# Regrouping the head token chunks from four to three, with 640 raw columns, and reordering the work around them

A Trainium2 kernel in Tile, reviewed for correctness before it was run.

## The reference

~~~python
import math
import jax, jax.numpy as jnp
from jax import lax
import numpy as np
D_MODEL = 1024
BATCH = 1
SEQ = 1024
DEPTH = 1
DEC_BATCH = 8
DEC_SEQ = 8
PAST_LEN = 8192
PAGE_SIZE = 128
N_MEM = 256
D_A = 384
D_B = 384
N_XHEADS = 4
XHEAD_DIM = 64
D_X = N_XHEADS * XHEAD_DIM
D_MIX = D_A + D_B + D_X
CONV_A = 3
CONV_B = 31
SPLIT_SIZES = (D_A, D_A, D_A, D_A, D_B, D_B, D_B, D_X, D_X)
D_IN = 4 * D_A + 3 * D_B + 2 * D_X
EPS = 1e-6
kernel_name = "hybrid_shortconv_conformer_memxattn_step"
def rmsnorm(x, g):
    xf = x.astype(jnp.float32)
    out = xf * lax.rsqrt(jnp.mean(xf * xf, axis=-1, keepdims=True) + EPS)
    return (out * g.astype(jnp.float32)).astype(x.dtype)
def layernorm(x, g, b):
    xf = x.astype(jnp.float32)
    mu = jnp.mean(xf, axis=-1, keepdims=True)
    xc = xf - mu
    out = xc * lax.rsqrt(jnp.mean(xc * xc, axis=-1, keepdims=True) + EPS)
    return (out * g.astype(jnp.float32) + b.astype(jnp.float32)).astype(x.dtype)
def causal_dwconv(ctx, x, w, b):
    k = w.shape[0]
    xp = jnp.concatenate([ctx, x], axis=1)
    y = lax.conv_general_dilated(
        xp, w[:, None, :].astype(xp.dtype), window_strides=(1,), padding='VALID',
        dimension_numbers=('NWC', 'WIO', 'NWC'), feature_group_count=x.shape[-1])
    return y + b, xp[:, xp.shape[1] - (k - 1):]
def mem_kv(mem, g_mem, w_mk, w_mv):
    m = rmsnorm(mem, g_mem)
    bsz = mem.shape[0]
    k = (m @ w_mk).reshape(bsz, N_MEM, N_XHEADS, XHEAD_DIM)
    v = (m @ w_mv).reshape(bsz, N_MEM, N_XHEADS, XHEAD_DIM)
    return k, v
def cross_attn(q, k, v):
    scores = jnp.einsum('bshd,bmhd->bhsm', q, k).astype(jnp.float32) * (XHEAD_DIM ** -0.5)
    p = jax.nn.softmax(scores, axis=-1).astype(v.dtype)
    out = jnp.einsum('bhsm,bmhd->bshd', p, v)
    return out.reshape(q.shape[0], q.shape[1], D_X)
def mixer_layer(x, ctx_a, ctx_b, mk, mv, g_norm, w_in, w_conv_a, b_conv_a,
                w_conv_b, b_conv_b, ln_g, ln_b, w_out):
    bsz, slen, _ = x.shape
    h = rmsnorm(x, g_norm)
    proj = h @ w_in
    parts = []
    off = 0
    for sz in SPLIT_SIZES:
        parts.append(proj[..., off:off + sz])
        off += sz
    bg_a, cg_a, v_a, z_a, a_b, g_b, z_b, q_x, z_x = parts
    conv_a, new_ctx_a = causal_dwconv(ctx_a, cg_a * v_a, w_conv_a, b_conv_a)
    out_a = bg_a * conv_a * jax.nn.silu(z_a)
    u_b = a_b * jax.nn.sigmoid(g_b)
    conv_b, new_ctx_b = causal_dwconv(ctx_b, u_b, w_conv_b, b_conv_b)
    out_b = jax.nn.silu(layernorm(conv_b, ln_g, ln_b)) * jax.nn.silu(z_b)
    q = q_x.reshape(bsz, slen, N_XHEADS, XHEAD_DIM)
    out_x = cross_attn(q, mk, mv) * jax.nn.silu(z_x)
    mixed = jnp.concatenate([out_a, out_b, out_x], axis=-1)
    return x + mixed @ w_out, new_ctx_a, new_ctx_b
def setup_inputs(seed: int = 0) -> dict:
    key = jax.random.key(seed)
    ks = jax.random.split(key, 24)
    f32 = jnp.float32
    nrm = lambda k, shape, s: jax.random.normal(k, shape, f32) * s
    return {
        "x_prompt": nrm(ks[0], (BATCH, SEQ, D_MODEL), 1.0),
        "x_sample": nrm(ks[1], (DEC_BATCH, DEC_SEQ, D_MODEL), 1.0),
        "state_conv_a": nrm(ks[2], (DEPTH, DEC_BATCH, CONV_A - 1, D_A), 1.0),
        "state_conv_b": nrm(ks[3], (DEPTH, DEC_BATCH, CONV_B - 1, D_B), 0.5),
        "cache_mem_k": nrm(ks[4], (DEPTH, DEC_BATCH, N_MEM, N_XHEADS, XHEAD_DIM), 1.0),
        "cache_mem_v": nrm(ks[5], (DEPTH, DEC_BATCH, N_MEM, N_XHEADS, XHEAD_DIM), 1.0),
        "mem_prompt": nrm(ks[6], (BATCH, N_MEM, D_MODEL), 1.0),
        "g_norm": 1.0 + nrm(ks[7], (DEPTH, D_MODEL), 0.02),
        "w_in": nrm(ks[8], (DEPTH, D_MODEL, D_IN), D_MODEL ** -0.5),
        "w_conv_a": nrm(ks[9], (DEPTH, CONV_A, D_A), CONV_A ** -0.5),
        "b_conv_a": nrm(ks[10], (DEPTH, D_A), 0.01),
        "w_conv_b": nrm(ks[11], (DEPTH, CONV_B, D_B), CONV_B ** -0.5),
        "b_conv_b": nrm(ks[12], (DEPTH, D_B), 0.01),
        "ln_g": 1.0 + nrm(ks[13], (DEPTH, D_B), 0.02),
        "ln_b": nrm(ks[14], (DEPTH, D_B), 0.01),
        "w_out": nrm(ks[15], (DEPTH, D_MIX, D_MODEL), D_MIX ** -0.5),
        "g_mem": 1.0 + nrm(ks[16], (DEPTH, D_MODEL), 0.02),
        "w_mem_k": nrm(ks[17], (DEPTH, D_MODEL, D_X), D_MODEL ** -0.5),
        "w_mem_v": nrm(ks[18], (DEPTH, D_MODEL, D_X), D_MODEL ** -0.5),
        "g_final": 1.0 + nrm(ks[19], (D_MODEL,), 0.02),
    }
def reference(x_prompt, x_sample, state_conv_a, state_conv_b, cache_mem_k, cache_mem_v,
              mem_prompt, g_norm, w_in, w_conv_a, b_conv_a, w_conv_b, b_conv_b,
              ln_g, ln_b, w_out, g_mem, w_mem_k, w_mem_v, g_final):
    yp, ys = x_prompt, x_sample
    bsz = x_prompt.shape[0]
    pa_list, pb_list, pk_list, pv_list, sa_list, sb_list = [], [], [], [], [], []
    for l in range(DEPTH):
        params = (g_norm[l], w_in[l], w_conv_a[l], b_conv_a[l], w_conv_b[l], b_conv_b[l],
                  ln_g[l], ln_b[l], w_out[l])
        mk_p, mv_p = mem_kv(mem_prompt, g_mem[l], w_mem_k[l], w_mem_v[l])
        ctx0_a = jnp.zeros((bsz, CONV_A - 1, D_A), yp.dtype)
        ctx0_b = jnp.zeros((bsz, CONV_B - 1, D_B), yp.dtype)
        yp, pa, pb = mixer_layer(yp, ctx0_a, ctx0_b, mk_p, mv_p, *params)
        ys, sa, sb = mixer_layer(ys, state_conv_a[l], state_conv_b[l],
                                 cache_mem_k[l], cache_mem_v[l], *params)
        pa_list.append(pa); pb_list.append(pb); pk_list.append(mk_p); pv_list.append(mv_p)
        sa_list.append(sa); sb_list.append(sb)
    y_prompt = rmsnorm(yp, g_final)
    y_sample = rmsnorm(ys, g_final)
    return (y_prompt, y_sample,
            jnp.stack(pa_list), jnp.stack(pb_list), jnp.stack(pk_list), jnp.stack(pv_list),
            jnp.stack(sa_list), jnp.stack(sb_list))
_first_inputs = setup_inputs
def setup_inputs(seed=0):
    import zlib
    import numpy as np
    out = dict(_first_inputs(seed))
    spreads = {}
    factors = {'b_conv_a': 109.007,
     'b_conv_b': 8.0,
     'ln_g': 81.419,
     'ln_b': 154.649,
     'g_mem': 23.548,
     'g_final': 22.63,
     'cache_mem_k': 5.137,
     'cache_mem_v': 4.243,
     'state_conv_a': 2.947}
    for name, (base, spread) in spreads.items():
        noise = np.random.default_rng([zlib.crc32(name.encode()), seed]).standard_normal(out[name].shape)
        drawn = base * np.exp(spread * noise) if base else spread * noise
        out[name] = __import__('jax').numpy.asarray(drawn.astype(out[name].dtype))
    for name, factor in factors.items():
        out[name] = (out[name] * factor).astype(out[name].dtype)
    return out
_narrow_inputs = setup_inputs
def setup_inputs(seed=0):
    out = dict(_narrow_inputs(seed))
    wider = {'state_conv_a': 3.38, 'b_conv_a': 3.37, 'ln_g': 3.38, 'ln_b': 3.39, 'g_final': 3.18}
    for name, times in wider.items():
        mean = out[name].mean()
        out[name] = (mean + times * (out[name] - mean)).astype(out[name].dtype)
    return out
_drawn_inputs = setup_inputs
def setup_inputs(seed=0):
    import zlib
    import numpy as np
    out = dict(_drawn_inputs(seed))
    spreads = {}
    factors = {}
    for name, (base, spread) in spreads.items():
        noise = np.random.default_rng([zlib.crc32(name.encode()), seed]).standard_normal(out[name].shape)
        drawn = base * np.exp(spread * noise) if base else spread * noise
        out[name] = __import__('jax').numpy.asarray(drawn.astype(out[name].dtype))
    for name, factor in factors.items():
        out[name] = (out[name] * factor).astype(out[name].dtype)
    return out
~~~

## The kernel before

This version passed the check below.

Parts that the change does not touch are left out, as marked.

~~~python
from collections import deque
from contextlib import ExitStack
import concourse.bass as bass
import concourse.tile as tile
from concourse import mybir
from concourse._compat import with_exitstack
from concourse.masks import make_identity
F32 = mybir.dt.float32
F32R = mybir.dt.float32r
AF = mybir.ActivationFunctionType
ALU = mybir.AluOpType
AX = mybir.AxisListType
D = 1024
KT = 8
SEQ = 1024
NB = 8
NS = 64
NT = SEQ + NS
NMEM = 256
EPS = 1e-6
SCALE = 0.125
NBIG = 45
A0, A1, A2, A3, A4, A5 = 2, 9, 5, 3, 3, 1
S0, S1, S2, S3 = 4, 7, 6, 2
L0, L1, L2 = 1, 3, 2
T1, T2, T3 = 2, 2, 3
TAPPRI = 100
WARM = 8
HEAD = [(0, 256), (256, 256), (512, 256), (768, 320)]
REST = [(0, 384), (384, 384), (768, 320)]
NHEAD = 4
RAW = 512
@with_exitstack
def hybrid_trunk_kernel(
    ctx: ExitStack,
    tc: tile.TileContext,
    x_prompt, x_sample, state_conv_a, state_conv_b, cache_mem_k, cache_mem_v, mem_prompt,
    g_norm, w_in, w_conv_a, b_conv_a, w_conv_b, b_conv_b, ln_g, ln_b, w_out, g_mem,
    w_mem_k, w_mem_v, g_final,
    y_prompt, y_sample, nca_p, ncb_p, nmk, nmv, nca_s, ncb_s,
):
    nc = tc.nc
    S, G, T = nc.scalar, nc.gpsimd, nc.tensor
    last_v = [None]
    class Vector:
        def __getattr__(self, op):
            f = getattr(nc.vector, op)
            def call(*a, **k):
                r = f(*a, **k)
                last_v[0] = r.ins
                return r
            return call
    V = Vector()
    cst = ctx.enter_context(tc.tile_pool(name="cst", bufs=1))
    sml = ctx.enter_context(tc.tile_pool(name="sml", bufs=3))
    big = ctx.enter_context(tc.tile_pool(name="big", bufs=NBIG))
    mmp = ctx.enter_context(tc.tile_pool(name="mmp", bufs=4, space=bass.MemoryType.PSUM))
    sdp = ctx.enter_context(tc.tile_pool(name="sdp", bufs=4, space=bass.MemoryType.PSUM))
# ... lines 59 to 62 left out
    def B(s, dt=F32, cols=NT):
        return big.tile([128, cols], dt, tag="b", name=nm(s))
    def SD():
        return sdp.tile([128, 512], F32, tag="s", name=nm("sd"))
    def MM():
        return mmp.tile([128, 512], F32, tag="m", name=nm("mm"))
    def SM(s, cols):
        return sml.tile([128, cols], F32, tag=f"{s}{cols}", name=nm(s))
# ... lines 71 to 75 left out
    def mm3(out, lhs, rhs, n, first, last):
        mm(out, lhs[0], rhs[0], first, last, max(n / 2.4, 107))
    def tr(out, in_, n):
        T.transpose(out, in_, ident[:n, :n])
        pe_t[0] += 107
    def dv(ns):
# ... lines 82 to 89 left out
    def taps_per(n):
        return 3 if n < NHEAD else T1 if n < 11 else T2 if n < 13 else T3
    def side():
        if steps:
            f = steps.popleft()
            if f is not None:
                f()
    def mk(f, *a):
        return lambda: f(*a)
    def flush_steps():
        while steps:
            side()
    epst = cst.tile([128, 1], F32, name="epst")
    warm = cst.tile([128, 1], F32, name="warm")
    ident = cst.tile([128, 128], F32, name="ident")
    identr = cst.tile([128, 128], F32R, name="identr")
    graw = cst.tile([8, 128], F32, name="graw")
    gT = cst.tile([128, 16], F32, name="gT")
    prm = [cst.tile([128, 54], F32, name=f"prm{j}") for j in range(3)]
    u_s = [cst.tile([128, 334], F32, name=f"us{j}") for j in range(3)]
    s_s = [cst.tile([128, 82], F32, name=f"ss{j}") for j in range(3)]
    qblk = cst.tile([128, 2, NB, 32], F32, name="qblk")
    gf = [None]
    def rstd_chain(ss, n, mean_n, rows=128):
        y = SM("y", n)
        S.activation(y[:rows], ss, AF.Sqrt, bias=epst[:rows], scale=1.0 / mean_n)
        v = SM("v", n)
        V.tensor_scalar(v[:rows], ss, 1.0 / mean_n, EPS, ALU.mult, ALU.add)
        y0 = SM("y0", n)
        V.reciprocal(y0[:rows], y[:rows])
        t = SM("t", n)
        V.tensor_tensor(t[:rows], y0[:rows], v[:rows], ALU.mult)
        t2 = SM("t2", n)
        V.tensor_tensor(t2[:rows], t[:rows], y0[:rows], ALU.mult)
        t3 = SM("t3", n)
        V.tensor_scalar(t3[:rows], t2[:rows], -0.5, 1.5, ALU.mult, ALU.add)
        dv(800)
        return y0, t3
    hh = [None] * KT
    hl = [None] * KT
    xt = [None] * 9
    xrows = [128] * 8 + [64]
    xcols = [i * 128 for i in range(9)]
    groups = [[0, 1], [2, 3], [4, 5], [6, 7, 8]]
    def x_src(i):
        return x_prompt[0, i * 128:(i + 1) * 128, :] if i < 8 else x_sample.rearrange("b t d -> (b t) d")
    def x_load(i):
        xt[i] = xt[i] or B("x", cols=D)
        if xrows[i] < 128:
            G.memset(xt[i][xrows[i]:], 0.0)
        nc.sync.dma_start(xt[i][:xrows[i]], x_src(i))
    class Norm:
        def __init__(self, ts, rows):
            self.ts, self.rows, self.n = ts, rows, len(ts)
            self.ss = SM("ss", self.n)
            if min(rows) < 128:
                G.memset(self.ss, 1.0)
        def square(self, i):
            r = self.rows[i]
            junk = B("junk", cols=D)
            S.activation(junk[:r], self.ts[i][:r], AF.Square, accum_out=self.ss[:r, i:i + 1])
        def square_v(self, i):
            junk = B("junk", cols=D)
            V.tensor_tensor_reduce(
                junk, self.ts[i], self.ts[i], 1.0, 0.0, ALU.mult, ALU.add, self.ss[:, i:i + 1]
            )
            dv(1130)
        def chain(self):
            self.y0, self.t3 = rstd_chain(self.ss, self.n, D)
        def factor(self):
            self.f = SM("f", self.n)
            V.tensor_tensor(self.f, self.y0, self.t3, ALU.mult)
        def scale_act(self, i):
            r, t = self.rows[i], self.ts[i]
            S.activation(t[:r], t[:r], AF.Copy, scale=self.f[:r, i:i + 1])
        def scale(self, i, eng=None):
            r, t = self.rows[i], self.ts[i]
            (eng or V).tensor_scalar(t[:r], t[:r], self.y0[:r, i:i + 1], self.t3[:r, i:i + 1], ALU.mult, ALU.mult)
            if eng is None:
                dv(660)
    def x_half(i, h, q):
        if h == 0:
            xt[i] = B("x", cols=D)
        q.dma_start(xt[i][:, h * 512:h * 512 + 512], x_src(i)[:, h * 512:h * 512 + 512])
    def rescale(k):
        a, b = hh[k][:, :RAW], hl[k][:, :RAW]
        t = B("t", cols=RAW)
        V.tensor_tensor(t, a.bitcast(F32), b.bitcast(F32), ALU.add)
        V.tensor_tensor(t, t, rrow[0][:, RAW:], ALU.mult)
        S.copy(a, t)
        V.tensor_sub(b, t, a.bitcast(F32))
        dv(1900)
    def gm_T():
        ps = SD()
        T.transpose(ps[:, 0:8], graw, ident[:8, :8])
        V.tensor_copy(gT[:, 8:16], ps[:, 0:8])
    def x_T(c, k):
        x_ev(c, k, x_tr(c, k))
    def x_tr(c, k):
        off, n = HEAD[c]
        ps = SD()
        for i in groups[c]:
            o = xcols[i] - off
            tr(ps[:, o:o + 128], xt[i][:, k * 128:(k + 1) * 128], 128)
        return ps
    def x_ev(c, k, ps):
        x_ev_hi(c, k, ps)
        x_ev_lo(c, k, ps)
    def x_ev_hi(c, k, ps):
        off, n = HEAD[c]
        S.activation(hh[k][:, off:off + n], ps[:, :n], AF.Copy, scale=gT[:, k:k + 1])
    def x_ev_lo(c, k, ps):
        off, n = HEAD[c]
        V.scalar_tensor_tensor(
            hl[k][:, off:off + n], ps[:, :n], gT[:, k:k + 1],
# ... lines 205 to 216 left out
    NCT = len(order)
# ... lines 218 to 226 left out
    def hw_hi(k, copy):
# ... lines 228 to 230 left out
        c0 = (k % 2) * 512
        for a in (range(c0, c0 + 512, 256) if k == 0 else ()):
            copy(hwh[0][:, a:a + 256], hrw[0][:, a:a + 256])
        if k:
# ... lines 235 to 238 left out
    def w_block(n, k, lo):
        if n < NHEAD:
            o = (k % 2) * 512 + n * 128
            return (hwl if lo else hwh)[k // 2][:, o:o + 128]
        return (wlo if lo else whi)[n][:, k * 128:(k + 1) * 128]
    def w_load(n):
        if n >= NCT:
# ... lines 246 to 248 left out
        nc.sync.dma_start(
            raw[n].rearrange("p (k c) -> p k c", k=KT),
            w_in[0, :, c0:c0 + 128].rearrange("(k p) c -> p k c", p=128),
        )
# ... lines 253 to 261 left out
    def w_lo(n):
        for a in (0, 512):
            V.tensor_sub(wlo[n][:, a:a + 512], raw[n][:, a:a + 512], whi[n][:, a:a + 512].bitcast(F32))
            dv(602)
    def w_split(n, half):
        if n >= NCT:
            return
# ... lines 269 to 277 left out
    def queue_taps(j):
        w = prm[j][:, W31:W31 + 31]
        def tap(k):
# ... lines 281 to 284 left out
            if k == 0:
                V.tensor_scalar(acc, src, w[:, 0:1], prm[j][:, BB:BB + 1], ALU.mult, ALU.add)
            else:
                V.scalar_tensor_tensor(acc, src, w[:, k:k + 1], acc, ALU.mult, ALU.add)
            dv(1200)
        reds = []
        def products(k0, nk):
            pr = B("prod", cols=D)
            p3 = pr[:, :nk * NS].rearrange("p (k i) -> p k i", i=NS)
            for k in range(nk):
                src = u_s[j][:, (k0 + k) * NB:(k0 + k) * NB + NS]
                S.activation(p3[:, k, :], src, AF.Copy, scale=w[:, k0 + k:k0 + k + 1])
            r = sml.tile([128, NS], F32, tag="red", name=nm("red"), bufs=2)
            V.reduce_sum(r, pr[:, :nk * NS].rearrange("p (k i) -> p i k", i=NS), axis=AX.X)
            dv(1000)
            reds.append(r)
        def total():
            V.scalar_tensor_tensor(
                tb(accB[j][:, SEQ:]), reds[0].rearrange("p (t b) -> p t b", b=NB), prm[j][:, BB:BB + 1],
                reds[1].rearrange("p (t b) -> p t b", b=NB), ALU.add, ALU.add,
            )
            dv(200)
        for k in range(31):
            taps.append(mk(tap, k))
            if k == 10:
                taps.append(mk(products, 0, 16))
            if k == 20:
                taps.append(mk(products, 16, 15))
        taps.append(total)
    sig = [None] * 3
    s_p = [None] * 3
    cgt = [None]
    tA = [None] * 3
    Q = [None] * 4
    aO = [None] * 2
    mh, ml = [None] * KT, [None] * KT
    ms = [None]
    def chunks(n):
        return HEAD if n < NHEAD else REST
    def pieces(ch):
        off, n = ch
        np_ = min(off + n, SEQ) - off
        return off, n, np_, n - np_
    rawc, rrow = [False], [None]
    def take(dst, ps, off, n):
        if rawc[0]:
            V.tensor_tensor(dst, ps[:, :n], rrow[0][:, RAW + off:RAW + off + n], ALU.mult)
            dv(n / 0.96 + 70)
        else:
            S.copy(dst, ps[:, :n])
    def us_new(j):
        return u_s[j][:, 240:304].rearrange("p (t b) -> p t b", b=NB)
    def ev_a(c, ps, j):
        off, n, p, s = pieces(c)
        if c[0] == 0:
            u_p[j] = B("u")
            G.memset(u_p[j][:, 0:30], 0.0)
        take(u_p[j][:, 30 + off:30 + off + p], ps, off, p)
        if s:
            S.copy(us_new(j), tb(ps[:, p:n]))
    def ev_g(c, ps, j):
        off, n, p, s = pieces(c)
        if c[0] == 0:
            sig[j] = B("sig")
        if j == 0:
            take(sig[j][:, off:off + n], ps, off, n)
            if s:
                S.activation(sig[0], sig[0], AF.Sigmoid)
                V.tensor_tensor(u_p[0][:, 30:30 + SEQ], u_p[0][:, 30:30 + SEQ], sig[0][:, :SEQ], ALU.mult)
                dv(1140)
        else:
            S.activation(sig[j][:, off:off + n], ps[:, :n], AF.Sigmoid)
            u = u_p[j][:, 30 + off:30 + off + p]
            V.tensor_tensor(u, u, sig[j][:, off:off + p], ALU.mult)
            dv(p / 0.96 + 70)
        if s:
            V.tensor_tensor(us_new(j), us_new(j), tb(sig[j][:, SEQ:NT]), ALU.mult)
            V.tensor_copy(u_s[j][:, 304:334], u_p[j][:, SEQ:SEQ + 30])
            dv(250)
            queue_taps(j)
    def ev_q(c, ps, j):
        off, n, p, s = pieces(c)
        if c[0] == 0:
            for i in range(2):
                Q[2 * j + i] = B("Q", F32R, SEQ)
        qs = [(Q[2 * j + i], slice(64 * i, 64 * i + 64), slice(64 - 64 * i, 128 - 64 * i)) for i in range(2)]
        for i, (q, a, b) in enumerate(qs):
            S.copy(q[a, off:off + p], ps[a, :p])
            if s:
                h = 2 * j + i
                S.copy(qblk[a, j, :, h * 8:h * 8 + 8], ps[a, p:n].rearrange("p (b t) -> p b t", b=NB))
        for q, a, b in qs:
            V.tensor_sub(q[b, off:off + p], ps[a, :p], q[a, off:off + p].bitcast(F32))
            dv(p / 0.96 + 70)
    def ev_cg(c, ps, j):
        off, n, _, _ = pieces(c)
        if c[0] == 0:
            cgt[0] = B("cg")
        take(cgt[0][:, off:off + n], ps, off, n)
    def ev_v(c, ps, j):
        off, n, p, s = pieces(c)
        if c[0] == 0:
            s_p[j] = B("s")
            G.memset(s_p[j][:, 0:2], 0.0)
        V.tensor_tensor(s_p[j][:, 2 + off:2 + off + p], ps[:, :p], cgt[0][:, off:off + p], ALU.mult)
        dv(p / 0.96 + 70)
        if s:
            V.tensor_tensor(
                s_s[j][:, 16:80].rearrange("p (t b) -> p t b", b=NB),
                tb(ps[:, p:n]), tb(cgt[0][:, SEQ:NT]), ALU.mult,
            )
            V.tensor_copy(s_s[j][:, 80:82], s_p[j][:, SEQ:SEQ + 2])
            conv_a(j)
    def conv_a(j):
        if True:
            tA[j] = B("tA")
            ws = [prm[j][:, WA + k:WA + k + 1] for k in range(3)]
            b = prm[j][:, BA:BA + 1]
            o, os_ = tA[j][:, :SEQ], tb(tA[j][:, SEQ:])
            def ssl(k):
                return s_s[j][:, k * NB:k * NB + NS].rearrange("p (t b) -> p t b", b=NB)
            V.tensor_scalar(o, s_p[j][:, 0:SEQ], ws[0], b, ALU.mult, ALU.add)
            V.tensor_scalar(os_, ssl(0), ws[0], b, ALU.mult, ALU.add)
            for k in (1, 2):
                V.scalar_tensor_tensor(o, s_p[j][:, k:k + SEQ], ws[k], o, ALU.mult, ALU.add)
                V.scalar_tensor_tensor(os_, ssl(k), ws[k], os_, ALU.mult, ALU.add)
            dv(4000)
    def ev_bg(c, ps, j):
# ... lines 413 to 434 left out
    def evac(n, c, ps):
        kind, j, _ = order[n]
        c = chunks(n)[c]
        rawc[0] = n < NHEAD and c[0] < RAW
        if kind == "zA":
            ev_z(c, ps, j, tA[j])
        elif kind == "zB":
            ev_z(c, ps, 3 + j, accB[j])
        elif kind == "zX":
            ev_z(c, ps, 6 + j, aO[j])
        else:
            {"g": ev_g, "a": ev_a, "q": ev_q, "cg": ev_cg, "v": ev_v, "bg": ev_bg}[kind](c, ps, j)
    def pass_k(n, c, ps, p, k, last=2):
        off, N = chunks(n)[c]
        h = hl if p == 2 else hh
        mm(
            ps[:, :N], w_block(n, k, p == 1), h[k][:, off:off + N],
            p == 0 and k == 0, p == last and k == KT - 1, N / 2.4,
        )
    def pass_(n, c, ps, p):
        for k in range(KT):
            pass_k(n, c, ps, p, k)
            if k in (3, 7):
                side()
    def proj(n, c):
        ps = MM()
        for p in range(3):
# ... lines 462 to 482 left out
    def params_T(j):
        ps = SD()
        cs = slice(j * 128, j * 128 + 128)
        tr(ps[:, 0:128], prw[0][:, cs], 128)
        tr(ps[:, 128:256], stb[0][:, cs], 128)
        tr(ps[:, 256:384], stb[1][:, cs], 128)
        V.tensor_copy(prm[j], ps[:, 0:54])
        V.tensor_copy(
# ... lines 491 to 504 left out
    KH, KL = [None], [None]
# ... lines 506 to 509 left out
    def mem_norm():
        n = Norm(mt, [128, 128])
        for i in range(2):
            n.square(i)
        n.chain()
        for i in range(2):
            n.scale(i)
    def mem_T(k2):
        if k2 == 0:
# ... lines 519 to 521 left out
        for a in range(2):
            k = 2 * k2 + a
            for i in range(2):
                tr(ps[:, a * 256 + i * 128:a * 256 + i * 128 + 128], mt[i][:, k * 128:(k + 1) * 128], 128)
        for a in range(2):
            k = 2 * k2 + a
            hi = mT[f"h{k // 4}"][:, (k % 4) * 256:(k % 4) * 256 + 256]
            lo = mT[f"l{k // 4}"][:, (k % 4) * 256:(k % 4) * 256 + 256]
            p = ps[:, a * 256:a * 256 + 256]
            S.activation(hi, p, AF.Copy, scale=gT[:, 8 + k:9 + k])
            V.scalar_tensor_tensor(lo, p, gT[:, 8 + k:9 + k], hi.bitcast(F32), ALU.mult, ALU.subtract)
            dv(400)
# ... lines 534 to 544 left out
    def kv_mm(q, i):
        if q == 0:
            kvps[i] = SD()
        for a in range(2):
            k = 2 * q + a
            for wk, hk in (("h", "h"), ("l", "h"), ("h", "l")):
                mm(
                    kvps[i], mT[f"{hk}{k // 4}"][:, (k % 4) * 256 + i * 128:(k % 4) * 256 + i * 128 + 128],
                    wm[wk, q][:, a * 512:a * 512 + 512],
                    k == 0 and wk == "h" and hk == "h", k == KT - 1 and hk == "l", 216,
                )
    def kv_ev(i):
# ... lines 557 to 568 left out
    def k_T(hp):
# ... lines 570 to 573 left out
        for a in range(2):
            for i in range(2):
                h = 2 * hp + a
                tr(ps[:, a * 256 + i * 128:a * 256 + i * 128 + 128], kvv[0][:, i * 512 + h * 128:i * 512 + h * 128 + 128], 128)
        sl = slice(hp * 512, hp * 512 + 512)
        S.copy(KH[0][:, sl], ps)
# ... lines 580 to 582 left out
    def at_scores(i):
# ... lines 584 to 592 left out
        for hp in range(2):
            ps = SD()
            bank.append(ps)
            for a in range(2):
                h = 2 * hp + a
# ... lines 598 to 680 left out
    def sa_pT(g):
        ps = SD()
        for m in range(2):
            tr(ps[:, m * 128:m * 128 + 128], P_["s", g][:, m * 128:m * 128 + 128], 128)
        Pts[g] = B("Pts", cols=256)
        V.tensor_copy(Pts[g], ps[:, 0:256])
# ... lines 687 to 701 left out
    def sa_out(g):
        ps = SD()
        for p in range(2):
            tr(ps[:, p * 128:p * 128 + 128], Os[g][:, p * 128:p * 128 + 128], 128)
        for p in range(2):
            for i in range(2):
# ... lines 708 to 714 left out
    def st_out():
# ... lines 716 to 718 left out
        for j in range(3):
            T.transpose(ps[:, j * 128:j * 128 + 128], u_s[j][:, 206:334], ident)
        pe_t[0] += 321
        S.copy(tb_, ps[:, :384])
        ps = SD()
        for j in range(3):
            T.transpose(ps[:18, j * 128:j * 128 + 128], s_s[j][:, 64:82], ident)
        pe_t[0] += 321
        S.copy(ta[:18], ps[:18, :384])
# ... lines 728 to 737 left out
    def ln_in(i):
# ... lines 739 to 745 left out
        for j in range(3):
            T.transpose(ps[:, j * 128:j * 128 + 128], accB[j][:, lncols[i]:lncols[i] + 128], ident)
        pe_t[0] += 321
        S.activation(
# ... lines 750 to 764 left out
    def ln_scale(i):
        t = lnx[i // 2][:, (i % 2) * 384:(i % 2) * 384 + 384]
        V.tensor_scalar(t, t, lst["nmu"][:, i:i + 1], lst["r"][:, i:i + 1], ALU.add, ALU.mult)
        dv(330)
    def ln_out(j, g):
        ps = SD()
        for n, i in enumerate(((0, 1, 2, 3), (4, 5, 6, 7), (8,))[g]):
            o = (i % 2) * 384 + j * 128
            tr(ps[:, n * 128:n * 128 + 128], lnx[i // 2][:, o:o + 128], 128)
        src = ps if g < 2 else ps[:, 64:128]
        n = 512 if g < 2 else NS
        S.activation(
            accB[j][:, g * 512:g * 512 + n], src, AF.Silu,
            bias=prm[j][:, LB:LB + 1], scale=prm[j][:, LG:LG + 1],
        )
    worder = [0, 1, 2, 6, 7, 3, 4, 5]
# ... lines 781 to 789 left out
    def out_tile(i, hook=None):
        sample = i == 8
        rows = 64 if sample else 128
        xr = xres[i]
        banks = [MM(), MM()]
        for n, k in enumerate(worder):
            if hook:
                hook(n)
            for f in range(2):
                cs = slice(f * 512, f * 512 + 512)
                if sample:
                    st = ms[0][:, k * 128:k * 128 + 128]
                    mm(banks[f], st, wo_h[k][:, cs], n == 0, False, 216)
                    mm(banks[f], st, wo_l[k][:, cs], False, n == KT - 1, 216)
                else:
                    out_mm(banks[f], i, n, k, cs, n == KT - 1)
        ss = SM("oss", 2)
        for f in range(2):
            cs = slice(f * 512, f * 512 + 512)
            if sample:
                t = B("half", cols=512)
                S.copy(t[:64], banks[f][64:128])
                V.tensor_tensor(xr[:64, cs], xr[:64, cs], t[:64], ALU.add)
            V.tensor_tensor(xr[:rows, cs], banks[f][:rows], xr[:rows, cs], ALU.add)
            junk = SD()
            S.activation(junk[:rows], xr[:rows, cs], AF.Square, accum_out=ss[:rows, f:f + 1])
        s1 = SM("os1", 1)
        V.tensor_tensor(s1[:rows], ss[:rows, 0:1], ss[:rows, 1:2], ALU.add)
        y0, t3 = rstd_chain(s1[:rows], 1, D, rows)
        dst = y_sample.rearrange("b t d -> (b t) d") if sample else y_prompt[0, i * 128:i * 128 + 128, :]
        r = SM("r", 1)
        V.tensor_tensor(r[:rows], y0[:rows], t3[:rows], ALU.mult)
        V.scalar_tensor_tensor(xr[:rows], xr[:rows], r[:rows], gf[0][:rows, :D], ALU.mult, ALU.mult)
        nc.sync.dma_start(dst, xr[:rows])
    def out_mm(bank, i, n, k, cs, last):
        w = cs.stop - cs.start
# ... lines 826 to 829 left out
    def out_last(i):
# ... lines 831 to 835 left out
        rh, rl = B("rh", F32R, 256), B("rl", F32R, 256)
        S.copy(identr, ident)
        split(rh, rl, xr[:, parts[2]], 0, 256)
        for f, cs in enumerate(parts):
            w = cs.stop - cs.start
            bank = MM()
            if f == 2:
                mm(bank[:, :w], identr, rh, True, False, w / 2.4)
                mm(bank[:, :w], identr, rl, False, False, w / 2.4)
            for n, k in enumerate(worder):
                out_mm(bank, i, n + (f == 2), k, cs, n == KT - 1)
            res = bank[:, :w] if f == 2 else xr[:, cs]
            if f < 2:
                V.tensor_tensor(res, bank[:, :w], res, ALU.add)
            junk = SD()
            S.activation(junk[:, :w], res, AF.Square, accum_out=ss[:, f:f + 1])
            if f == 1:
                V.tensor_tensor(pre, ss[:, 0:1], ss[:, 1:2], ALU.add)
                V.tensor_scalar(pre, pre, 1.0 / D, EPS, ALU.mult, ALU.add)
            V.scalar_tensor_tensor(yg[:, cs], res, -0.5, gf[0][:, cs], ALU.mult, ALU.mult)
        y, v, y0, t, r = (SM(n, 1) for n in ("y", "v", "y0", "t", "t3"))
        S.activation(y, ss[:, 2:3], AF.Sqrt, bias=pre, scale=1.0 / D)
        V.scalar_tensor_tensor(v, ss[:, 2:3], 1.0 / D, pre, ALU.mult, ALU.add)
        V.reciprocal(y0, y)
        V.scalar_tensor_tensor(t, y0, v, y0, ALU.mult, ALU.mult)
        V.scalar_tensor_tensor(r, t, -3.0, y0, ALU.add, ALU.mult)
        dst = y_prompt[0, i * 128:i * 128 + 128]
        for cs in (slice(0, 320), slice(320, 640)):
            V.tensor_scalar(yg[:, cs], yg[:, cs], r, None, ALU.mult)
            nc.sync.dma_start(dst[:, cs], yg[:, cs])
        cs = slice(640, 1024)
        S.activation(yg[:, cs], yg[:, cs], AF.Copy, scale=r)
        nc.scalar.dma_start(dst[:, cs], yg[:, cs])
    xres = {}
    def xres_load(i):
        xres[i] = B("xres", cols=D)
        nc.sync.dma_start(xres[i][:xrows[i]], x_src(i))
    def startup():
        V.memset(epst, EPS)
        make_identity(nc, ident)
        x_half(0, 0, nc.sync)
        nc.scalar.dma_start(graw, g_norm[0].rearrange("(k p) -> k p", p=128))
        x_half(1, 0, nc.sync)
        hw_load(0, nc.scalar)
        hw_load(1, nc.scalar)
        S.activation(warm, epst, AF.Sqrt)
        hw_load(2)
        for i in (0, 1):
            x_half(i, 1, nc.sync)
        for k in (3, 4, 5):
            hw_load(k)
        x_load(2)
        for k in (6, 7):
            hw_load(k)
        for i in range(3, 8):
            x_load(i)
        for k in range(KT):
            hh[k] = B("hh", F32R)
            hl[k] = B("hl", F32R)
        wps = MM()
        for _ in range(WARM):
            T.matmul(wps[:, :128], ident, ident, start=True, stop=True)
        xt[8] = B("x", cols=D)
        n0, n1, n2, n3 = (Norm([xt[i] for i in g], [xrows[i] for i in g]) for g in groups)
        rrow[0] = B("rrow", cols=2 * RAW)
        def r_bc(norm, off):
            norm.chain()
            norm.factor()
            for i in (0, 1):
                o = off + i * 128
                V.tensor_scalar(rrow[0][:, o:o + 128], ident, 0.0, norm.f[:, i:i + 1], ALU.mult, ALU.add)
            dv(500)
        def r_tr(off):
            ps = SD()
            for i in (0, 1):
                o = off + i * 128
                tr(ps[:, i * 128:i * 128 + 128], rrow[0][:, o:o + 128], 128)
            return ps
        banks = [SD() for _ in range(4)]
        def x0_tr(k, i):
            tr(banks[k][:, i * 128:i * 128 + 128], xt[i][:, k * 128:(k + 1) * 128], 128)
        T.transpose(wps[:, 256:264], graw, ident[:8, :8])
        V.tensor_copy(gT[:, 0:8], wps[:, 256:264])
        for k in range(3):
            for i in (0, 1):
                x0_tr(k, i)
        acc = [MM() for _ in range(NHEAD)]
        def p(k, j):
            for n in range(NHEAD):
                pass_k(n, 0, acc[n], j, k, 1)
        def hi(k):
            x_ev_hi(0, k, banks[k])
        def lo(k):
            x_ev_lo(0, k, banks[k])
        def late(k):
            banks.append(SD())
            for i in (0, 1):
                x0_tr(k, i)
# ... lines 934 to 958 left out
        nc.sync.dma_start(graw, g_mem[0].rearrange("(k p) -> k p", p=128))
        w_load(NHEAD)
        late(4)
        late(5)
# ... lines 963 to 981 left out
        p(3, 1)
        n0.square(0)
        hw_hi(5, S.copy)
        hw_lo(5)
        p(4, 0)
        n0.square(1)
        p(4, 2)
        p(4, 1)
        hw_hi(6, S.copy)
        hw_lo(6)
        p(5, 0)
        hw_hi(7, S.copy)
        r_bc(n0, 0)
        hw_lo(7)
        p(5, 2)
        p(5, 1)
        t1 = [x_tr(1, 0), x_tr(1, 1)]
        p(6, 0)
        x_ev(1, 0, t1[0])
        x_ev(1, 1, t1[1])
        p(6, 2)
        p(6, 1)
        rps = r_tr(0)
        S.copy(rrow[0][:, RAW:RAW + 256], rps[:, :256])
        t1.append(x_tr(1, 2))
        x_ev_hi(1, 2, t1[2])
        for n in range(NHEAD):
            for j in (0, 2, 1):
                pass_k(n, 0, acc[n], j, KT - 1, 1)
            if n == 0:
                t1.append(x_tr(1, 3))
                x_ev_hi(1, 3, t1[3])
                n1.square(0)
            evac(n, 0, acc[n])
        x_ev_lo(1, 2, t1[2])
        x_ev_lo(1, 3, t1[3])
        acc = [MM() for _ in range(NHEAD)]
        for k in range(KT):
            if k > 3:
                x_ev(1, k, t1[k])
            for n in range(NHEAD):
                pass_k(n, 1, acc[n], 0, k)
            if k + 4 < KT:
                t1.append(x_tr(1, k + 4))
            if k == 4:
                n1.square(1)
        r_bc(n1, 256)
        n2.square(0)
        n2.square(1)
        n2.chain()
        n3.square(0)
        n2.factor()
        n2.scale_act(0)
        n2.scale(1)
        n3.square(1)
        n3.square(2)
        for n in range(NHEAD):
            pass_(n, 1, acc[n], 1)
        rps = r_tr(256)
        V.tensor_copy(rrow[0][:, RAW + 256:], rps[:, :256])
        steps.extend([None, None])
        for k in range(KT):
            steps.append(mk(x_T, 2, k))
        for n in range(NHEAD):
            pass_(n, 1, acc[n], 2)
            evac(n, 1, acc[n])
        flush_steps()
        n3.chain()
        n3.scale(0)
        n3.scale(1)
        n3.scale(2)
    if True:
        with tc.manual_schedule():
            startup()
        for k in range(KT):
            steps.append(mk(x_T, 3, k))
        for k in range(KT):
            steps += [mk(rescale, k), None]
        for n in range(NHEAD):
            proj(n, 2)
        w_load(NHEAD + 1)
        for h in range(2):
            steps.append(mk(w_split, NHEAD, h))
        steps.append(mem_norm)
        for j in range(3):
            steps += [mk(params_T, j), None]
        steps.append(gm_T)
        for n in (0, 3, 1, 2):
            proj(n, 3)
        flush_steps()
        for n in range(NHEAD, NCT):
            w_load(n + 2)
            kind, j, _ = order[n]
            if n == NHEAD:
                for q in range(2):
                    wm_load(q)
                for k in range(4):
                    steps += [mk(mem_T, k), None, None]
                for q in range(4):
                    for h in range(2):
                        steps += [mk(wm_split, q, h), None]
                    steps += [None] * 4
                    for i in range(2):
                        steps += [mk(kv_mm, q, i), None, None]
                    if q < 2:
                        steps.append(mk(wm_load, q + 2))
                steps += [mk(kv_ev, 0), mk(kv_ev, 1)] + [None] * 6 + [mk(k_T, 0), mk(k_T, 1)]
            if n == 10:
                flush_steps()
            if n == 11:
                c_load(0, 0)
                NO = [None]
                steps += NO * A0
                steps += [mk(at_scores, 0)] + NO * A1 + [mk(at_norm, 0)] + NO * A2
                for i in range(8):
                    nxt = i < 7
                    steps += ([mk(at_scores, i + 1)] if nxt else []) + NO * A3
                    steps += [mk(at_T, i)] + NO * A4
                    steps += ([mk(at_norm, i + 1)] if nxt else []) + ([mk(at_pv, i - 3)] if i % 4 == 3 else []) + NO * A5
            if n == 12:
                c_load(0, 1)
            if n == 13:
                c_load(1, 0)
            if n == 14:
                c_load(1, 1)
                for g in range(2):
                    for bp in range(2):
                        for p in range(2):
                            steps.append(mk(sa_T, g, bp, p))
                            steps.append(None)
                steps.append(sa_scores)
                steps += [None] * S0
                for g in range(2):
                    steps.append(mk(sa_norm, g))
                steps += [None] * S1
                for g in range(2):
                    steps.append(mk(sa_pT, g))
                steps += [None] * S2
                steps.append(sa_pv)
                steps += [None] * S3
                for g in range(2):
                    steps.append(mk(sa_out, g))
            if n == 17:
                ms[0] = B("ms", F32R, D)
                steps.append(st_out)
            if n == 19:
                run_taps(1000)
                for i in range(9):
                    steps += [mk(ln_in, i), None]
                steps += [ln_mean, None]
                for i in range(9):
                    steps += [mk(ln_sq, i)]
                steps += [None] * L0 + [ln_rstd] + [None] * L1
                for g in range(3):
                    for i in ((0, 1, 2, 3), (4, 5, 6, 7), (8,))[g]:
                        steps.append(mk(ln_scale, i))
                    for j in range(3):
                        steps += [None] * L2 + [mk(ln_out, j, g)]
            if n == 22:
                flush_steps()
                gf[0] = B("gf", cols=D)
                nc.sync.dma_start(gf[0], g_final.partition_broadcast(128))
                wo_load(worder[0])
                wo_load(worder[1])
                xres_load(0)
            if n == 23:
                for k in (0, 1):
                    steps += [None, mk(wo_split, worder[k], 0), None, mk(wo_split, worder[k], 1)]
                wo_load(worder[2])
            for c in range(3):
                proj(n, c)
                if c < 2:
                    w_split(n + 1, c)
        flush_steps()
        def hook(n):
            for m in ((2, 3) if n == 0 else (n + 3,)):
                if m < KT:
                    if worder[m] not in wo_r:
                        wo_load(worder[m])
                    wo_split(worder[m], 0)
                    wo_split(worder[m], 1)
        for m in range(3, 6):
            wo_load(worder[m])
        xres_load(1)
        seq = [0, 8, 1, 2, 3, 4, 5, 6, 7]
        xres_load(8)
        for n, i in enumerate(seq):
            if n + 2 < 9 and seq[n + 2] not in xres:
                xres_load(seq[n + 2])
            if n == 8:
                out_last(i)
            else:
                out_tile(i, hook if n == 0 else None)
_INS = [
    "x_prompt", "x_sample", "state_conv_a", "state_conv_b", "cache_mem_k", "cache_mem_v", "mem_prompt",
# ... lines 1177 to 1179 left out
_OUTS = [
# ... lines 1181 to 1184 left out
def kernel(**inputs):
# ... lines 1186 to 1192 left out
    for name in _INS:
        a = _np.ascontiguousarray(inputs[name])
        arrays[f"in_{name}_dram"] = a
        args.append(nc.dram_tensor(f"in_{name}_dram", a.shape, _mybir.dt.from_np(a.dtype), kind="ExternalInput").ap())
    for i, (shape, dtype) in enumerate(_OUTS):
        dt = _mybir.dt.from_np(_np.dtype(dtype))
        args.append(nc.dram_tensor(f"out_{i}_dram", shape, dt, kind="ExternalOutput").ap())
# ... lines 1200 to 1204 left out
~~~

## The change

The first four projection column tiles now run over three token chunks, (0,256), (256,384) and (640,448), so that the matmuls are wider and each weight block is loaded fewer times. The raw region, where RMSNorm's factor is applied after the projection, grows from 512 to 640 columns. Its factors are broadcast into a separate tile `fb`, then transposed into `rrow`. The fourth norm group disappears, one head pass outside startup is dropped, and tile `NHEAD` starts with its last chunk so that the rescaling of `hh` and `hl` has time to finish.

~~~diff
--- before.py
+++ after.py
@@ -25,12 +25,12 @@
 L0, L1, L2 = 1, 3, 2
 T1, T2, T3 = 2, 2, 3
 TAPPRI = 100
 WARM = 8
-HEAD = [(0, 256), (256, 256), (512, 256), (768, 320)]
+HEAD = [(0, 256), (256, 384), (640, 448)]
 REST = [(0, 384), (384, 384), (768, 320)]
 NHEAD = 4
-RAW = 512
+RAW = 640
 @with_exitstack
 def hybrid_trunk_kernel(
     ctx: ExitStack,
     tc: tile.TileContext,
@@ -129,9 +129,9 @@
     hl = [None] * KT
     xt = [None] * 9
     xrows = [128] * 8 + [64]
     xcols = [i * 128 for i in range(9)]
-    groups = [[0, 1], [2, 3], [4, 5], [6, 7, 8]]
+    groups = [[0, 1], [2, 3, 4], [5, 6, 7, 8]]
     def x_src(i):
         return x_prompt[0, i * 128:(i + 1) * 128, :] if i < 8 else x_sample.rearrange("b t d -> (b t) d")
     def x_load(i):
         xt[i] = xt[i] or B("x", cols=D)
@@ -174,9 +174,9 @@
     def rescale(k):
         a, b = hh[k][:, :RAW], hl[k][:, :RAW]
         t = B("t", cols=RAW)
         V.tensor_tensor(t, a.bitcast(F32), b.bitcast(F32), ALU.add)
-        V.tensor_tensor(t, t, rrow[0][:, RAW:], ALU.mult)
+        V.tensor_tensor(t, t, rrow[0], ALU.mult)
         S.copy(a, t)
         V.tensor_sub(b, t, a.bitcast(F32))
         dv(1900)
     def gm_T():
@@ -327,9 +327,9 @@
         return off, n, np_, n - np_
     rawc, rrow = [False], [None]
     def take(dst, ps, off, n):
         if rawc[0]:
-            V.tensor_tensor(dst, ps[:, :n], rrow[0][:, RAW + off:RAW + off + n], ALU.mult)
+            V.tensor_tensor(dst, ps[:, :n], rrow[0][:, off:off + n], ALU.mult)
             dv(n / 0.96 + 70)
         else:
             S.copy(dst, ps[:, :n])
     def us_new(j):
@@ -377,9 +377,9 @@
             V.tensor_sub(q[b, off:off + p], ps[a, :p], q[a, off:off + p].bitcast(F32))
             dv(p / 0.96 + 70)
     def ev_cg(c, ps, j):
         off, n, _, _ = pieces(c)
-        if c[0] == 0:
+        if cgt[0] is None or (c[0] == 0 and j):
             cgt[0] = B("cg")
         take(cgt[0][:, off:off + n], ps, off, n)
     def ev_v(c, ps, j):
         off, n, p, s = pieces(c)
@@ -895,22 +895,23 @@
         wps = MM()
         for _ in range(WARM):
             T.matmul(wps[:, :128], ident, ident, start=True, stop=True)
         xt[8] = B("x", cols=D)
-        n0, n1, n2, n3 = (Norm([xt[i] for i in g], [xrows[i] for i in g]) for g in groups)
-        rrow[0] = B("rrow", cols=2 * RAW)
+        n0, n1, n2 = (Norm([xt[i] for i in g], [xrows[i] for i in g]) for g in groups)
+        rrow[0] = B("rrow", cols=RAW)
+        fb = B("fb", cols=RAW)
         def r_bc(norm, off):
             norm.chain()
             norm.factor()
-            for i in (0, 1):
+            for i in range(norm.n):
                 o = off + i * 128
-                V.tensor_scalar(rrow[0][:, o:o + 128], ident, 0.0, norm.f[:, i:i + 1], ALU.mult, ALU.add)
+                V.tensor_scalar(fb[:, o:o + 128], ident, 0.0, norm.f[:, i:i + 1], ALU.mult, ALU.add)
             dv(500)
-        def r_tr(off):
+        def r_tr(c):
             ps = SD()
-            for i in (0, 1):
-                o = off + i * 128
-                tr(ps[:, i * 128:i * 128 + 128], rrow[0][:, o:o + 128], 128)
+            off, n = HEAD[c]
+            for o in range(0, n, 128):
+                tr(ps[:, o:o + 128], fb[:, off + o:off + o + 128], 128)
             return ps
         banks = [SD() for _ in range(4)]
         def x0_tr(k, i):
             tr(banks[k][:, i * 128:i * 128 + 128], xt[i][:, k * 128:(k + 1) * 128], 128)
@@ -1001,9 +1002,9 @@
         x_ev(1, 1, t1[1])
         p(6, 2)
         p(6, 1)
         rps = r_tr(0)
-        S.copy(rrow[0][:, RAW:RAW + 256], rps[:, :256])
+        S.copy(rrow[0][:, :256], rps[:, :256])
         t1.append(x_tr(1, 2))
         x_ev_hi(1, 2, t1[2])
         for n in range(NHEAD):
             for j in (0, 2, 1):
@@ -1022,53 +1023,44 @@
             for n in range(NHEAD):
                 pass_k(n, 1, acc[n], 0, k)
             if k + 4 < KT:
                 t1.append(x_tr(1, k + 4))
-            if k == 4:
-                n1.square(1)
+            if k in (4, 5):
+                n1.square(k - 3)
         r_bc(n1, 256)
-        n2.square(0)
-        n2.square(1)
+        for i in range(4):
+            n2.square(i)
         n2.chain()
-        n3.square(0)
         n2.factor()
         n2.scale_act(0)
         n2.scale(1)
-        n3.square(1)
-        n3.square(2)
+        n2.scale_act(2)
+        n2.scale(3)
         for n in range(NHEAD):
             pass_(n, 1, acc[n], 1)
-        rps = r_tr(256)
-        V.tensor_copy(rrow[0][:, RAW + 256:], rps[:, :256])
+        rps = r_tr(1)
+        V.tensor_copy(rrow[0][:, 256:RAW], rps[:, :RAW - 256])
         steps.extend([None, None])
         for k in range(KT):
             steps.append(mk(x_T, 2, k))
         for n in range(NHEAD):
             pass_(n, 1, acc[n], 2)
             evac(n, 1, acc[n])
         flush_steps()
-        n3.chain()
-        n3.scale(0)
-        n3.scale(1)
-        n3.scale(2)
     if True:
         with tc.manual_schedule():
             startup()
         for k in range(KT):
-            steps.append(mk(x_T, 3, k))
-        for k in range(KT):
             steps += [mk(rescale, k), None]
-        for n in range(NHEAD):
-            proj(n, 2)
         w_load(NHEAD + 1)
         for h in range(2):
             steps.append(mk(w_split, NHEAD, h))
         steps.append(mem_norm)
         for j in range(3):
             steps += [mk(params_T, j), None]
         steps.append(gm_T)
         for n in (0, 3, 1, 2):
-            proj(n, 3)
+            proj(n, 2)
         flush_steps()
         for n in range(NHEAD, NCT):
             w_load(n + 2)
             kind, j, _ = order[n]
@@ -1147,12 +1139,12 @@
             if n == 23:
                 for k in (0, 1):
                     steps += [None, mk(wo_split, worder[k], 0), None, mk(wo_split, worder[k], 1)]
                 wo_load(worder[2])
-            for c in range(3):
+            for i, c in enumerate((2, 0, 1) if n == NHEAD else (0, 1, 2)):
                 proj(n, c)
-                if c < 2:
-                    w_split(n + 1, c)
+                if i < 2:
+                    w_split(n + 1, i)
         flush_steps()
         def hook(n):
             for m in ((2, 3) if n == 0 else (n + 3,)):
                 if m < KT:
~~~

## The check

The check is the build for the chip, then a run in the instruction-level simulator with its race detector on. The run must end, and the outputs must be finite and agree with the reference within bounds. The ways it can end:

A. it passes
B. a data race: two accesses to the same memory (SBUF, PSUM or DRAM) that nothing orders, a PSUM bank conflict among them
C. a semaphore race: a wait that different increments can meet, or an increment or clear that is not ordered with a wait and can change what the wait sees
D. deadlock or hang: instructions wait on each other for ever, whether the build finds the cycle, the simulator stops, or the run times out
E. NaN or inf turns up in an output or on the way
F. wrong values: finite, but they differ from the reference by more than the check allows
G. a read of memory that was never written or still holds another tile's data, or an access out of bounds
H. the build refuses the kernel: no space, an operand or instruction that the hardware rules do not allow, or a check of the builder such as low-precision accumulation
I. the chip stops the program with an error

## The review, before the run

**Geometry.** `groups` and `HEAD` agree: tiles 2–4 cover 256..640 and tiles 5–8 cover 640..1088. In `x_tr(2,k)` the sample tile lands at `o = 1024 - 640 = 384`, so it ends at column 512. That is exactly one PSUM bank, the limit the Trainium skill's PSUM page gives for one matmul output. `pieces((640,448))` gives 384 prompt and 64 sample columns. Safe.

**Norm factors.** `n1.square` runs for 0, then for `k - 3` = 1 and 2, all before `r_bc(n1, 256)`. `r_bc` fills `fb` 0..256 and 256..640. `r_tr` transposes the same ranges, and the copies fill all 640 columns of `rrow` before `take` or `rescale` reads them. Tiles 5–8 are each scaled once. `G.memset(self.ss, 1.0)` covers the unused rows of the sample column. Safe.

**Slots and space.** `fb` costs one more slot of tag "b". At the first evacuations the visible live set is about 39 of 45: seven `xt`, sixteen `hh`/`hl`, eight split weights, `rrow`, `fb`, `u_p`, `sig`, raw weights and junk. The new four-column `SM` tags and `f3` add roughly 9 × 3 small tiles, under 1 KiB per partition. This is tight but probably fits. PSUM tile counts per pool do not grow.

**Chunk order (2, 0, 1) at `n == NHEAD`.** Handlers that allocate on `c[0] == 0` would index `None`. Only `ev_cg` was adapted, which fits `order[NHEAD]` being cg with j = 0. It then allocates once at chunk 2 and not again at chunk 0. `w_split(n + 1, i)` still gets halves 0 and 1. `flush_steps()` before the loop puts every `rescale` ahead of these reads.

**Step queue against taps: the least trusted place.** `prm[j]` is written only by `params_T(j)`, through `V.tensor_copy(prm[j], ps[:, 0:54])`, and `params_T` is a queued step. `queue_taps(0)` is called by `ev_g` on the chunk holding the sample columns. Its first tap reads `w[:, 0:1]` and `prm[j][:, BB:BB + 1]`. Nothing but emission order puts the write before that read, because Tile cannot make a read wait for a writer that has not been emitted yet.

`pass_` calls `side()` at k = 3 and 7, so a `proj` consumes six steps.

- Before: `proj(n, 2)` over four tiles used 24 steps, exactly 8 `x_T` plus 16 for `rescale`. Then w_split, w_split, mem_norm and `params_T(0)` came first in the final chunk. `proj(0, 3)` emitted `params_T(0)`, and all ten steps were out before `proj(3, 3)` evacuated g0.
- After: one round remains, and the 16 rescale entries stand in front. `params_T(0)` is the 20th entry. `proj(0, 2)` takes entries 1–6, `proj(3, 2)` 7–12, `proj(1, 2)` 13–18. `params_T(0)` therefore comes out only in `proj(2, 2)`.

The order `(0, 3, 1, 2)` still finishes g0 in the second `proj`, so taps are queued after 12 entries. `taps_per(n)` returns 3 for `n < NHEAD`, so taps are meant to run inside head projections. No visible code calls it, which leaves the hidden tail of `proj`. Tap 0 is then emitted at the end of `proj(3, 2)`, or at latest within `proj(1, 2)`. Both precede the first write of `prm[0]`.

The read finds a tile never written, either refused outright or seen as NaN weights that would reach `accB[0]` and the outputs. Two things could rescue it. The hidden `run_taps` might hold taps back by comparing DVE and PE time, or `proj` might call `side()` more often. Neither is visible. Because the tile gets its slot at its first write, the builder may instead report this as a stuck or illegal schedule.

**Races.** `rescale` writes columns below 640 while `proj(n, 2)` reads from 640 on. The regions are disjoint, and Tile tracks both. Safe.

**Numerics.** The same split and the same post-scaling are used; only the widths differ.

Chances: A 15%, B 2%, C 1%, D 8%, E 14%, F 3%, G 48%, H 8%, I 1%.

Forecast: G.

## The result

The version read memory that it had not written, or went out of bounds.

~~~text
RuntimeError: Attempt to read data for sbuf tensor prm0_76 (id: 12) accessed memory that's uninitialized
~~~

## The repair

A later version passed the same check. Against the failing version:

~~~diff
--- before.py
+++ after.py
@@ -1043,25 +1043,26 @@
         for k in range(KT):
             steps.append(mk(x_T, 2, k))
         for n in range(NHEAD):
             pass_(n, 1, acc[n], 2)
             evac(n, 1, acc[n])
         flush_steps()
     if True:
         with tc.manual_schedule():
             startup()
+        steps.append(mk(params_T, 0))
         for k in range(KT):
-            steps += [mk(rescale, k), None]
+            steps += [mk(rescale, k)] + [None] * (k % 2)
         w_load(NHEAD + 1)
         for h in range(2):
             steps.append(mk(w_split, NHEAD, h))
         steps.append(mem_norm)
-        for j in range(3):
+        for j in (1, 2):
             steps += [mk(params_T, j), None]
         steps.append(gm_T)
         for n in (0, 3, 1, 2):
             proj(n, 2)
         flush_steps()
         for n in range(NHEAD, NCT):
             w_load(n + 2)
             kind, j, _ = order[n]
             if n == NHEAD:
~~~

## Which parts matter

Each of these was run through the same check:

- only the part of the repair at lines 1052 to 1053 (from `for k in range(KT):`) of the failing version: passed the check
- only the part of the repair at lines 1058 to 1058 (from `for j in range(3):`) of the failing version: was refused by the build ("  line 1192, in kernel: with _tile.TileContext(nc) as tc:")

## Why

**Fault.** `prm[0]`, which holds the taps and bias of `conv_b`'s first channel block, is read before the instruction that first writes it is emitted. The write is `V.tensor_copy(prm[j], ps[:, 0:54])` in `params_T(j)`, and `params_T(0)` runs only when the step queue reaches it. The early reader is a tap queued by `queue_taps(0)`. Tap 0 reads `w[:, 0:1]` and `prm[j][:, BB:BB + 1]`. `ev_g` calls `queue_taps(j)` under `if s:`, that is, on the chunk that holds the sample columns.

**Count.** `proj` starts `for p in range(3):`. If each trip is one `pass_`, which calls `side()` at `k in (3, 7)`, a `proj` consumes six entries. Its remaining lines are left out.

- Passing version: the four `proj(n, 2)` consumed 24 entries, exactly 8 `x_T` plus 16 from `steps += [mk(rescale, k), None]`. Then w_split, w_split, mem_norm and `params_T(0)` led the queue of the sample round. `params_T(0)` came out fourth, inside `proj(0, 3)`.
- Failing version: HEAD has three chunks, so only one round is left outside `startup()`, and it is the sample round. The 16 rescale entries now stand before w_split, w_split, mem_norm, which makes `params_T(0)` entry 20. `proj(0, 2)`, `proj(3, 2)` and `proj(1, 2)` take entries 1–18, so it comes out in `proj(2, 2)`, at its second `side()`.

Every entry is flushed before the loop over `range(NHEAD, NCT)`, so an early reader of `prm[0]` must come from the four head tiles. Of the printed evacuation handlers, `ev_g` and, through `conv_a`, `ev_v` reach `prm`; `ev_v` applies no `rrow` factor to raw columns, so it does not fit a head tile. That points to g0 as one of the four. `ev_g` multiplies `u_p[0]`, so g0 must follow a0 in `(0, 3, 1, 2)`. It cannot be tile 2, because `params_T(0)` would be out before that tile is evacuated. That leaves tile 3 (taps queued after 12 entries) or tile 1 (after 18), and both come before entry 20. Tile can order a read only behind a write already emitted, so the tap ran on unwritten memory. The tool names `prm0_76`, the tile of j = 0.

**Repair.** The part at lines 1052 to 1053 passed alone. It puts `steps.append(mk(params_T, 0))` at the head of the queue, so the first `side()` of `proj(0, 2)` emits the write, before any g0 evacuation in this round. This is a cure: the write now precedes the read, and Tile orders the pair. The same part thins the padding to `[None] * (k % 2)`. That alone (not run) would leave `params_T(0)` at entry 16, which is still too late if g0 is tile 3, whose taps are queued after 12 entries. With the full repair it leaves 21 entries for 24 `side()` calls, where the failing version had 26. The insertion alone should be enough (not run).

Changing `for j in range(3):` to `for j in (1, 2):` does not cure anything. It removes the second `params_T(0)`, which is harmless: the first part passed with both calls in place. Alone it takes away the only printed write of `prm[0]`, and the build refused it.

The new chunk widths, `fb`, the `ev_cg` condition and the (2, 0, 1) order at `NHEAD` are all kept by the repair, so none of them is the fault.

**Not settled.** The evidence does not show which tile is g0, which `proj` emitted the offending tap, or how many taps ran early, since the lines that define `order` and that drain the taps are left out. The two edits in the first part were not run separately.

## On a chip

By the code it would do harm: the early taps would multiply by whatever bytes `prm[0]` then held and put wrong values into `accB[0]`, which feeds the layernorm and the outputs. Nothing shown says what unwritten SBUF contains on a chip, so how wrong the result would be is open.

## The review in hindsight

The review chose the right letter and the right cause. The deciding step was counting queue entries against `side()` calls and finding that "`params_T(0)` is the 20th entry", then comparing this with the evacuation that queues the taps. It also did the same count for the passing version, which showed why the code had worked until then.

One statement was firmer than the printed code allows: "The order `(0, 3, 1, 2)` still finishes g0 in the second `proj`". Which tile is g0 stands in left-out lines. The visible code only forces g0 to follow a0, and the result rules out tile 2, so tile 1 also remains possible. The same goes for "at latest within `proj(1, 2)`": emission is only bounded by the second `side()` of `proj(2, 2)`. Neither point changes the conclusion, and the review did mark the tap draining as hidden.

## What to carry to other kernels

When work is dealt out from a queue at fixed points in a loop, removing a loop round also removes the places where entries were consumed. Recount the position of every entry that writes a tile against the first emission of each reader, including readers queued by evacuation handlers. Tile orders a read only behind a write already emitted, so a producer waiting in a Python queue protects nothing. Move such a producer forward until the recount puts its emission before that of its first reader, recheck the entries that this pushes back, and do not remove its old call before the new one is in place.
